# A change to a kernel

A Trainium2 kernel in raw Bass. Each change is traced through the code before it is run; then its result is given, and at the end why.

## The inputs

From the reference program:

~~~python
D_MODEL = 1024
BATCH = 1
SEQ = 256
DEPTH = 2
GRID_W = 64
CTX_LEN = 256
N_MIXERS = 4
D_FF = -(-8 * D_MODEL // (3 * 256)) * 256
DEEPNORM_ALPHA = (2 * DEPTH) ** 0.25
DEEPNORM_BETA = (8 * DEPTH) ** -0.25
LN_EPS = 1e-5
RMS_EPS = 1e-6
ROPE_BASE = 10000.0
CHUNK = 64
NEG_INF = -1e30
RET_HEADS = 4
RET_DK = D_MODEL // RET_HEADS
RET_DV = 2 * RET_DK
NA_HEADS = 16
NA_DH = D_MODEL // NA_HEADS
NA_WIN_ROWS = 8
NA_WIN_COLS = 16
NA_QBLOCK_W = 16
NA_BAND_W = NA_QBLOCK_W + NA_WIN_COLS
MLA_HEADS = 16
MLA_NOPE = 64
MLA_ROPE = 32
MLA_V = 64
MLA_Q_LORA = 512
MLA_KV_LORA = 256
MLA_QBLOCK = 128
HG_EXPAND = 128
HG_HEADS = D_MODEL // HG_EXPAND
HG_DI = D_MODEL // HG_HEADS
HG_FDIM = HG_HEADS * HG_EXPAND
DN_HEADS = 8
DN_HEAD_DIM = 128
DN_WIDTH = DN_HEADS * DN_HEAD_DIM
DN_CONV = 4
DN_CHUNK = 64
DA_HEADS = 12
DA_HEAD_DIM = 64
DA_WIDTH = DA_HEADS * DA_HEAD_DIM
DA_PATTERNS = ((128, 1), (512, 4), (2048, 16))
DA_BLOCK = 128
ALIBI_MAX_EXP = 8.0
D_FF_2 = 2816
N_ADA = 9
def setup_inputs(seed=0):
    out = dict(first_inputs(seed))
    for name, value in second_inputs(seed + 1).items():
        if name != "x":
            out[name + "_2"] = value
    return out
def setup_inputs(seed=0):
    import zlib
    import numpy as np
    out = dict(_drawn_inputs(seed))
    spreads = {}
    factors = {'ada_b': 5.332,
     'ln_g': 2.697,
     'na_rpb': 8.0,
     'ln_ffn1_2': 8.0,
     'ln_mix_2': 8.0,
     'ln_ffn2_2': 8.0,
     'a_log_2': 2.702,
     'dn_norm_2': 8.0,
     'final_norm_2': 2.832}
    for name, (base, spread) in spreads.items():
        noise = np.random.default_rng([zlib.crc32(name.encode()), seed]).standard_normal(out[name].shape)
        drawn = base * np.exp(spread * noise) if base else spread * noise
        out[name] = __import__('jax').numpy.asarray(drawn.astype(out[name].dtype))
    for name, factor in factors.items():
        out[name] = (out[name] * factor).astype(out[name].dtype)
    return out
~~~

## The kernel

This version passes the check below. Parts that the changes do not touch are left out, as marked.

~~~python
from contextlib import ExitStack, contextmanager
import numpy as np
import concourse.bass as bass
from concourse import mybir
F32 = mybir.dt.float32
F32R = mybir.dt.float32r
ALU = mybir.AluOpType
ACT = mybir.ActivationFunctionType
AX = mybir.AxisListType
P = 128
T = 256
D = 1024
KD = D // P
# ... lines 14 to 17 left out
RMS_EPS = 1e-6
RING = 4
SIDE1 = 768
# ... lines 21 to 23 left out
NA_H, NA_COLS, GRID = 16, 31, 64
DN_H = 8
DA_H, DA_DH = 12, 64
DA_W = DA_H * DA_DH
HALF = P // 2
NLEV = 7
TRI = 3 * P
IN_Z, IN_BA = 3 * D, 4 * D
# ... lines 32 to 36 left out
    ident = np.eye(P)
    ones = np.ones((P, P))
# ... lines 39 to 41 left out
    rows, cols = (t // GRID).astype(np.float32), (t % GRID).astype(np.float32)
# ... lines 43 to 62 left out
        row, col = (p % HALF)[:, None] >> j, np.arange(HALF)[None, :] >> j
        low = (row // 2 == col // 2) & (row % 2 == 1) & (col % 2 == 0)
# ... lines 65 to 69 left out
class Program:
    def __init__(self, nc, counted):
# ... lines 72 to 76 left out
        self.last = {}
        self.loops = []
        self.n_loops = 0
        self.eng = {"pe": nc.tensor, "dve": nc.vector, "act": nc.scalar, "pool": nc.gpsimd, "sp": nc.sync}
        for engine in ("pe", "dve", "act", "pool"):
            self.sem("done_" + engine, engine)
            self.last[engine] = ("done_" + engine,)
            self.sem("settled_" + engine)
        self.sem("settled_sp")
    def sem(self, name, owner=None):
        self.sems[name] = self.nc.alloc_semaphore(name)
        self.base[name] = 0
        self.owner[name] = owner
        return name
# ... lines 91 to 97 left out
    def now(self, engine):
        return [self.at(name) for name in self.last[engine]]
    def wait(self, engine, *values):
        for v in values:
            if v is not None and not (isinstance(v[1], int) and v[1] <= 0):
                self.eng[engine].wait_ge(self.sems[v[0]], v[1])
    def up(self, ins, name, n=1):
        ins.then_inc(self.sems[name], n)
        self.base[name] += n
        if self.owner[name]:
            self.last[self.owner[name]] = (name,)
        return self.at(name)
    def settle(self, engine):
        self.eng[engine].sem_inc(self.sems["settled_" + engine], 1)
# ... lines 112 to 116 left out
    def fence(self):
        now = {e: self.now(e) for e in self.last}
        for e in now:
            self.wait(e, *[v for o in now for v in now[o]])
# ... lines 121 to 124 left out
        before = dict(self.base)
# ... lines 126 to 140 left out
def build(nc, a, out, slopes, upto=99):
    p = Program(nc, slopes)
    V, S, G, TE, SY = nc.vector, nc.scalar, nc.gpsimd, nc.tensor, nc.sync
    fixed = ExitStack()
    def sb(stack, name, shape, dt=F32):
        return stack.enter_context(nc.sbuf_tensor(name, shape, dt))
# ... lines 147 to 153 left out
    sq = sb(fixed, "squares", [P, KD, T])
    table0 = sb(fixed, "ident_ones", [P, 2 * P])
    ident, ones = table0[:, 0:P], table0[:, P:2 * P]
    par = sb(fixed, "vectors", [P, 6, P])
    cact = sb(fixed, "silu_c", [P, 3 * KD])
    mods1 = sb(fixed, "modulation_1", [P, 2, 6 * KD, 2])
    mods2 = sb(fixed, "modulation_2", [P, 2, 9 * KD])
    cur = sb(fixed, "modulation_now", [P, 9 * KD])
# ... lines 162 to 166 left out
    banks = [nc.alloc_psum_tensor(f"bank{i}", [P, 512], F32) for i in range(8)]
    GB = [[banks[0], banks[1]], [banks[2], banks[3]]]
    AB = banks[4:8]
    arrived = [p.sem(f"weights_arrived{i}") for i in range(RING)]
    slot_read = [p.sem(f"slot_read{i}", "dve") for i in range(RING)]
    used = [p.sem(f"weights_used{i}", "pe") for i in range(2)]
    evac = [p.sem(f"evacuated{i}", "dve") for i in range(2)]
    vecs = p.sem("vectors_arrived")
    st = {"slot": 0, "pair": 0, "set": 0, "staged": [], "side": []}
    def load(parts):
# ... lines 177 to 182 stand in the diff
            tot = sum(x.shape[2] for x in parts)
            dst = raw[s][:, 0:kc * tot].rearrange("p (k c) -> p k c", k=kc)[:, :, off:off + c]
            p.up(SY.dma_start(dst, ap), arrived[s], 16)
            off += c
        return s, parts[0].shape[1] * off
    def stage(parts):
        s, n = load(parts)
        b = st["pair"]
        st["pair"] = 1 - b
        hi, lo, src = w_hi[b][:, 0:n], w_lo[b][:, 0:n], raw[s][:, 0:n]
        t = act(hi, src, ACT.Copy, after=[p.at(arrived[s]), p.at(used[b])])
        dve(V.tensor_tensor, lo, src, hi.bitcast(F32), ALU.subtract, after=[t], also=slot_read[s])
        st["staged"].append((s, b, parts[0].shape[1]))
    def slab(compute, evacuate, keep_set=False):
# ... lines 197 to 200 left out
        p.wait("pe", p.at(slot_read[s]), p.at(evac[i]))
        w = [x[b][:, :].rearrange("p (k c) -> p k c", k=kc) if kc * (SLOT // kc) == SLOT
             else x[b][:, 0:kc * (SLOT // kc)].rearrange("p (k c) -> p k c", k=kc) for x in (w_hi, w_lo)]
        last = compute(w, GB[i], b)
# ... lines 205 to 209 left out
    def wview(b, kc, c):
        return [x[b][:, 0:kc * c].rearrange("p (k c) -> p k c", k=kc) for x in (w_hi, w_lo)]
    def passes(out_, l, r, first, last):
        TE.matmul(out_, l[0], r[0], start=first, stop=False)
        TE.matmul(out_, l[0], r[1], start=False, stop=False)
        return TE.matmul(out_, l[1], r[0], start=False, stop=last)
    def feature_major(out_, w, c0, act_, toks, kc=KD, k0=0, first=True, last=True):
        for k in range(kc):
            m = passes(out_, [x[:, k, c0:c0 + P] for x in w], [x[:, k0 + k, toks] for x in act_],
                       first and k == 0, last and k == kc - 1)
        return m
    def token_major(out_, w, c0, c1, act_, tok0, kc=KD):
# ... lines 222 to 225 left out
    def stream(n, parts, one, m=RING, side=None):
# ... lines 227 to 243 left out
    def wv(ap):
        return ap.rearrange("(k p) n -> p k n", p=P)
    def cols(v, c0, n):
        return v[:, :, bass.ds(c0, n)]
# ... lines 248 to 275 left out
    x_in = p.sem("tokens_arrived")
    for g, srcs in enumerate(groups):
        r0 = 0
        for s_ in srcs:
            vector_load(rows[r0:r0 + s_.shape[0], g, :], s_)
            r0 += s_.shape[0]
    for half, src in enumerate((a["x"], a["ctx"])):
        p.up(SY.dma_start(tok[:, half, :, :], src[0].rearrange("(a p) n -> p a n", p=P)), x_in, 16)
    p.wait("pe", p.at(vecs))
    for g, srcs in enumerate(groups):
        r0 = sum(s_.shape[0] for s_ in srcs)
        t = p.do("pe", TE.transpose, AB[g % 4][:, 0:r0], rows[0:r0, g, :], ident[0:r0, 0:r0],
                 after=[*p.now("dve")] if g >= 4 else [])
        dve(V.tensor_copy, par[:, g, 0:r0], AB[g % 4][:, 0:r0], after=[t])
        if g == 0:
            act(cact[:, :], par[:, 0, 0:3 * KD], ACT.Silu, after=[*p.now("dve")])
    for e in ("dve", "act"):
# ... lines 293 to 299 stand in the diff
                st["set"] = 1 - i
                ws = raw[s][:, :].rearrange("p (k c) -> p k c", k=KD)
                p.wait("pe", p.at(arrived[s]), p.at(slot_read[(s - 2) % RING]))
                for k in range(KD):
                    m = TE.matmul(GB[i][0][0:2, 0:T], cact[:, k:k + KD + 1:KD], ws[:, k, :], start=k == 0,
                                  stop=k == KD - 1)
# ... lines 306 to 320 stand in the diff
    def side_steps(wk, c0, width, vec_cols):
        def step(k):
            i = k % 2
            buf = side_w[i][:, 0:width]
            p.wait("sp", p.at(side_read[i]))
            p.up(SY.dma_start(buf, wk[:, k, bass.ds(c0, width)]), side_in[i], 16)
            p.wait("dve", p.at(side_in[i]), *p.now("dve"), *p.now("pe") if k == 0 else [])
            for n, v in enumerate(vec_cols):
                acc, c = side_acc[:, n * width:(n + 1) * width], cact[:, v + k:v + k + 1]
                also = side_read[i] if n == len(vec_cols) - 1 else None
# ... lines 331 to 335 left out
    def side_finish(width, dst, bias):
        n = width // P
        bank, raised = GB[st["set"]][0], evac[st["set"]]
# ... lines 339 to 350 left out
    def rsqrt(dst, src, scale, eps, after):
        t = dve(V.tensor_scalar, dst, src, scale, eps, ALU.mult, ALU.add, after=after)
        t = act(dst, dst, ACT.Sqrt, after=[t])
        return dve(V.reciprocal, dst, dst, after=[t])
    def bc(x, n):
        return x.unsqueeze(1).broadcast_to([P, n, x.shape[1]])
    def layer_norm(hx, gcol, bcol):
# ... lines 358 to 360 left out
        for q in range(2):
            x = hx[:, 4 * q:4 * q + 4, :]
            t = dve(V.tensor_tensor, x, x, bc(stat[0][:, 0:T], 4), ALU.subtract, after=[t])
            t2 = act(sq[:, 4 * q:4 * q + 4, :], x, ACT.Square, after=[t], settled=True)
        p.wait("pe", t2)
# ... lines 366 to 377 left out
        return dve(V.tensor_tensor, lo, tmp, hi.bitcast(F32), ALU.subtract, after=[t, th])
    def split(x, hi, lo, after, settled=False):
        th = act(hi, x, ACT.Copy, after=after, settled=settled)
        return dve(V.tensor_tensor, lo, x, hi.bitcast(F32), ALU.subtract, after=[th])
    def feed_forward(gate_up, w_down, act_, out_one, side=None):
# ... lines 383 to 390 left out
                def compute(_, bank, __):
                    for c in range(2):
                        m = feature_major(bank[0][:, c * T:(c + 1) * T], w, c * P, act_, slice(0, T))
                    return m
                def evacuate(bank, t, raised):
                    t1 = act(gate[q][:, :], bank[0][:, 0:T], ACT.Silu, after=[t])
                    t2 = dve(V.tensor_tensor, prod[q][:, :], gate[q][:, :], bank[0][:, T:2 * T], ALU.mult,
                             after=[t1], also=raised)
                    hi, lo = (x[:, bass.ds(i, 1), :].rearrange("p a t -> p (a t)") for x in mid)
                    split(prod[q][:, :], hi, lo, [t2], settled=True)
# ... lines 401 to 406 left out
            def parts(i, j):
                return [cols(wd[j % 2], i * 2 * P + (j // 2) * P, P)]
# ... lines 409 to 415 left out
                    def compute(_, bank, __):
                        return feature_major(bank[0][:, (j // 2) * T:(j // 2 + 1) * T], w, 0, mid, slice(0, T),
                                             kc=HK, k0=(j % 2) * HK, first=j % 2 == 0, last=j % 2 == 1)
                    def evacuate(bank, t, raised):
                        out_one(i * 2, bank[0][:, 0:T], t, None)
                        out_one(i * 2 + 1, bank[0][:, T:2 * T], t, raised)
# ... lines 422 to 438 left out
    def nm():
        names[0] += 1
        return f"tmp{names[0]}"
    cosT, sinT, dist, colwin = t1tab[:, 0:T], t1tab[:, T:2 * T], t1tab[:, 2 * T:4 * T], t1tab[:, 4 * T:4 * T + GRID]
    tab_t = p.up(SY.dma_start(t1tab[:, :], a["table1"]), p.sem("table1_arrived"), 16)
    pad_d = nc.dram_tensor("rpb_padded", [NA_H, 7, 2 * GRID], F32)
    exp_d = nc.dram_tensor("rpb_expanded", [GRID, NA_H * 7, GRID], F32)
    bias_sem = p.sem("bias_tables")
    t = pool(G.memset, pad[:, :], 0.0)
    p.wait("pool", t)
    for hh in range(NA_H):
# ... lines 450 to 452 left out
    t = p.up(G.dma_start(pad_d[:, :, :].rearrange("h j c -> (h j) c"), pad[:, :]), bias_sem, 16)
    p.wait("pool", t)
    with p.loop(GRID) as c:
        p.up(G.dma_start(exp_d[bass.ds(c, 1), :, :].rearrange("o r c -> (o r) c"),
                         pad_d[:, :, bass.ds(GRID - 1 - c, GRID)].rearrange("h j c -> (h j) c")), bias_sem, 16)
    bias_t = p.at(bias_sem)
    p.wait("pe", p.at(x_in))
    for half in range(2):
        for tt in range(2):
# ... lines 462 to 472 left out
    def tail(layer, half, w13, w2, side=None):
# ... lines 474 to 476 left out
        with ExitStack() as f:
# ... lines 478 to 483 left out
            def out_one(c, psum, t, raised):
                hc = hx[:, bass.ds(c, 1), :].rearrange("p a t -> p (a t)")
                g_ = small[:, 0:1]
                t0 = dve(V.tensor_copy, g_, cur[:, bass.ds(c + 5 * KD, 1)], after=[*p.now("dve")])
                t0 = dve(V.tensor_scalar, hc, hc, ALPHA, None, ALU.mult)
                dve(V.scalar_tensor_tensor, hc, psum, g_, hc, ALU.mult, ALU.add, after=[t, t0], also=raised)
            w13v = wv(w13)
            feed_forward([w13v[:, :, 0:FF], w13v[:, :, FF:2 * FF]], wv(w2), af, out_one, side)
        layer_norm(hx, gb(C_LNG, 1), gb(C_LNB, 1))
        p.fence()
    def sb_half(half):
        return hb[:, bass.ds(half, 1), :, :].rearrange("p a k t -> p (a k) t")
    def modulation_of(layer, vec):
        t = dve(V.tensor_copy, cur[:, 0:6 * KD], mods1[:, layer, :, bass.ds(vec, 1)].rearrange("p c v -> p (c v)"),
                after=[*p.now("dve")])
        for c in (1, 4):
            t = dve(V.tensor_scalar, cur[:, c * KD:(c + 1) * KD], cur[:, c * KD:(c + 1) * KD], 1.0, None, ALU.add,
                    after=[t])
        return t
    def both_modulated(layer, am, tmp):
        for half in range(2):
            t = modulation_of(layer, half)
            p.wait("act", t)
            for k in range(KD):
                sl = slice(half * T, (half + 1) * T)
# ... lines 509 to 515 stand in the diff
        tmp = stat[1:3]
        both_modulated(0, am, [x[:, 0:T] for x in tmp])
        dve(V.memset, y[:, :, :], 0.0)
        lg = small[:, 8:16]
        t = act(lg, ret_dec[:, :], ACT.Exp, after=[p.at(vecs)])
        dve(V.tensor_scalar, lg, lg, -1.0, None, ALU.mult, after=[t])
        Pc = sb(f, "ret_probs_ctx", [P, 2, T])
        Pm = sb(f, "ret_probs", [P, 4, T])
        o = sb(f, "ret_out", [P, 4, 2 * T])
# ... lines 525 to 539 stand in the diff
                stage([cols(wi, hd * RET_DK, RET_DK)])
                for which, dst in enumerate((q, k_)):
                    nxt = [cols(wi, hd * RET_DK + D, RET_DK)] if which == 0 else \
                          [cols(wi, hd * RET_DV + 2 * D, T)]
                    stage(nxt)
                    w = wview(st["staged"][0][1], KD, T)
                    def compute(_, bank, __):
                        for c in range(2):
                            m = feature_major(bank[c][:, :], w, c * P, am, slice(0, 2 * T))
                        return m
                    def evacuate(bank, t, raised):
# ... lines 551 to 553 left out
                        A, B = tmp[0], tmp[1]
                        t1 = dve(V.tensor_tensor, A[:, 0:T], x1, cosT, ALU.mult, after=[t, tab_t, *p.now("dve"), *p.now("act")])
                        t1 = dve(V.tensor_tensor, A[:, T:2 * T], x2, sinT, ALU.mult)
                        t1 = dve(V.tensor_tensor, B[:, 0:T], x1, sinT, ALU.mult)
                        t1 = dve(V.tensor_tensor, B[:, T:2 * T], x2, cosT, ALU.mult)
# ... lines 559 to 562 left out
                for j in range(2):
# ... lines 564 to 568 left out
                    def compute(_, bank, __):
                        for tt in range(4):
                            m = token_major(bank[tt // 2][:, (tt % 2) * T:(tt % 2 + 1) * T], w, 0, T, am, tt * P)
                        return m
                    def evacuate(bank, t, raised):
                        for c in range(2):
                            dve(V.tensor_copy, v[:, 2 * c:2 * c + 2, j * T:(j + 1) * T],
                                bank[c][:, :].rearrange("p (a n) -> p a n", a=2), after=[t],
                                also=raised if c else None)
# ... lines 578 to 582 left out
                A, B = tmp[0][:, :], tmp[1][:, :]
# ... lines 584 to 623 left out
                p.wait("pe", t2)
# ... lines 625 to 627 left out
            with ExitStack() as g2:
# ... lines 629 to 631 left out
                for j in range(2):
                    stage([cols(wi, hd * RET_DV + (4 * D + T), T)] if j == 0 else [cols(wo_h, 0, T)])
                    w = wview(st["staged"][0][1], KD, T)
                    def compute(_, bank, __):
                        for c in range(2):
                            m = feature_major(bank[c][:, :], w, c * P, am, slice(0, 2 * T))
                        return m
                    def evacuate(bank, t, raised):
                        for c in range(2):
                            A = tmp[c][:, :]
# ... lines 642 to 652 left out
                    def compute(_, bank, __):
                        for c in range(2):
                            m = feature_major(bank[c][:, :], w, c * P, z, slice(0, 2 * T), kc=4)
                        return m
                    def evacuate(bank, t, raised):
                        for c in range(2):
                            yc = y[:, 2 * j + c, :]
                            dve(V.tensor_tensor, yc, yc, bank[c][:, :], ALU.add, after=[t],
                                also=raised if c else None)
# ... lines 662 to 665 left out
        for half in range(2):
# ... lines 667 to 672 left out
    def dump(src):
        with ExitStack() as f:
            rows_out = [sb(f, nm(), [P, D]) for _ in range(2)]
            for tt in range(2):
# ... lines 677 to 682 left out
                p.wait("sp", t)
                p.up(SY.dma_start(out[0, tt * P:(tt + 1) * P, :], rows_out[tt][:, :]), stored, 16)
            p.wait("sp", p.at(stored))
            p.wait("pool", p.at(bias_sem))
    stored = p.sem("stored")
# ... lines 688 to 692 left out
        st["side"] = side_steps(wv(a["ada_w_2"][layer]), block * SW, SW, (2 * KD,))
# ... lines 694 to 700 left out
    def attention(pairs, parts, project, bias_of, bias_done, scores, chunks, probs, transposed, value_pair, values, dst,
                  side=None):
        def one_pair(n, even, ahead, further):
# ... lines 704 to 706 left out
            p.wait("pe", p.at(evac[st["set"] ^ 1]), p.at(bias_done))
# ... lines 708 to 741 left out
            for e in range(2):
                p.wait("pe", *tT[2 * e:2 * e + 2], p.at(raised))
# ... lines 744 to 769 left out
    with ExitStack() as f:
# ... lines 771 to 775 left out
        k_ = sb(f, nm(), [P, 2 * T])
# ... lines 777 to 784 left out
            def compute(_, bank, __):
                for tt in range(4):
                    m = token_major(bank[tt // 2][:, (tt % 2) * T:(tt % 2 + 1) * T], w, 0, T, am, tt * P)
                return m
            def evacuate(bank, t, raised):
                for c in range(2):
                    dve(V.tensor_copy, v[:, 2 * c:2 * c + 2, bass.ds(i * T, T)],
                        bank[c][:, :].rearrange("p (a n) -> p a n", a=2), after=[t], also=raised if c else None)
            slab(compute, evacuate)
        stream(4, lambda i: [cols(wq, i * T + 2 * D, T)], values)
        u_sem = p.sem("na_bias_arrived")
        u_done = p.sem("na_bias_ready", "pool")
        p.wait("pool", bias_t)
        ex = exp_d[:, :, :].rearrange("c (g e j) k -> g c e j k", g=NA_H // 2, e=2)
        def na_bias(n, free):
            p.wait("pool", *free)
            for half in range(2):
                for e in range(2):
                    src = ex[bass.ds(n, 1), :, e, 1 - half:7 - half, :].rearrange("g c j k -> c (g j) k")
                    p.up(G.dma_start(U[half * GRID:(half + 1) * GRID, e, :, :], src), u_sem, 16)
            u = U[:, :, :, :].rearrange("p e j k -> p (e j) k")
            pool(G.tensor_tensor, out=u, in0=u, in1=bc(colwin, 12), op=ALU.add, after=[p.at(u_sem), tab_t], also=u_done)
        def na_project(n):
            w = wview(st["staged"][0][1], KD, T)
            def compute(_, bank, __):
                feature_major(bank[0][:, 0:T], w, 0, am, slice(0, T))
                return feature_major(bank[1][:, :], w, P, am, slice(0, 2 * T))
            def evacuate(bank, t, raised):
                t1 = act(k_[:, :], bank[1][:, :], ACT.Copy, after=[t])
                dve(V.tensor_scalar, q[:, :], bank[0][:, 0:T], (D // NA_H) ** -0.5, None, ALU.mult, after=[t, t1],
                    also=raised)
# ... lines 816 to 833 left out
        dve(V.tensor_scalar, hx, hx, ALPHA, None, ALU.mult, after=[*p.now("dve")])
        p.wait("dve", *p.now("dve"))
        p.wait("pe", *p.now("dve"))
        def residual(src, wvw, kc, hx, gate_cols, scale=None):
            def one(i):
                w = wview(st["staged"][0][1], kc, T)
                def compute(_, bank, __):
                    for c in range(2):
                        m = feature_major(bank[0][:, c * T:(c + 1) * T], w, c * P, src, slice(0, T), kc=kc)
                    return m
# ... lines 844 to 864 left out
    p.wait("sp", *[v for e in p.last for v in p.now(e)])
    tab2 = p.up(SY.dma_start(t2tab[:, :], a["table2"]), p.sem("table2_arrived"), 16)
# ... lines 867 to 871 left out
    da_dist, da_lnc, gt_m, le_m, incl, strict = (take(n) for n in (TRI, TRI, P, T, TRI, TRI))
# ... lines 873 to 884 left out
    cw_l = sb(b2, "conv_now", [P, 4, 3, DN_H])
# ... lines 886 to 892 left out
    def normed(hx, j, am, tmp):
        t = rms_scale(hx, stat[0][:, 0:T])
        t = dve(V.tensor_tensor, sq[:, :, :], hx, bc(stat[0][:, 0:T], KD), ALU.mult, after=[t, *p.now("pe")])
        for k in range(KD):
            sh, sc = cur[:, 3 * j * KD + k:3 * j * KD + k + 1], cur[:, (3 * j + 1) * KD + k:(3 * j + 1) * KD + k + 1]
# ... lines 898 to 901 left out
    def macaron(l, j, wg, wu, wd):
        with ExitStack() as f:
            am = [sb(f, nm(), [P, KD, T], F32R) for _ in range(2)]
            tmp = [sb(f, nm(), [P, T]) for _ in range(2)]
            normed(h, j, am, tmp)
            def out_one(c, psum, t, raised):
                hc = h[:, bass.ds(c, 1), :].rearrange("p a t -> p (a t)")
                g_ = small[:, 0:1]
                t0 = dve(V.tensor_copy, g_, cur[:, bass.ds(c + (3 * j + 2) * KD, 1)], after=[*p.now("dve")])
                dve(V.scalar_tensor_tensor, hc, psum, g_, hc, ALU.mult, ALU.add, after=[t, t0], also=raised)
# ... lines 912 to 917 stand in the diff
            u = [sb(f, nm(), [P, KD, T], F32R) for _ in range(2)]
            tmp = [sb(f, nm(), [P, T]) for _ in range(2)]
            ya = sb(f, "branch_a", [P, KD, T])
            zo = sb(f, "dn_gate_out", [P, DN_H, T])
            beta = sb(f, "beta", [P, 2, DN_H])
            gdec = sb(f, "log_decay", [P, 2, DN_H])
            rk = sb(f, "key_scale", [P, 2, 2, DN_H])
            rqb = sb(f, "query_scale_beta", [P, 2, 2, DN_H])
            normed(h, 1, u, tmp)
            wi = lv(a["w_in_2"], l)
# ... lines 928 to 930 left out
            def compute(_, bank, __):
                for tt in range(2):
                    m = token_major(bank[0][:, tt * 16:(tt + 1) * 16], wba, 0, 16, u, tt * P)
                return m
            def evacuate(bank, t, raised):
                dve(V.tensor_copy, ba[:, :, :].rearrange("p a n -> p (a n)"), bank[0][:, 0:32], after=[t], also=raised)
# ... lines 937 to 958 left out
            with ExitStack() as f2:
                vb = sb(f2, "dn_v_beta", [P, DN_H, 2, P])
                MT = sb(f2, "dn_m_t", [P, DN_H, TRI])
                Aqk = sb(f2, "dn_qk", [P, DN_H, TRI])
                with ExitStack() as f3:
                    qa = sb(f3, "dn_q", [P, DN_H, T])
                    ka = sb(f3, "dn_k", [P, DN_H, T])
# ... lines 966 to 1069 stand in the diff
                    XTc = sb(f3, "inv_tiles_t", [P, 2, DN_H, HALF])
                    Y = [sb(f3, nm(), [P, DN_H, HALF]) for _ in range(2)]
                    fl = lambda x: x.rearrange("p a t -> p (a t)")
                    rows_of = [slice(0, HALF), slice(HALF, P)]
                    blk = [slice(i * HALF, (i + 1) * HALF) for i in range(DN_H)]
                    def each_tile(bank, lhs, rhs):
                        p.settle("pe")
# ... lines 1077 to 1091 left out
                    for j in range(1, NLEV - 1):
                        ty = []
                        for tt in range(2):
# ... lines 1095 to 1097 left out
                            ty.append(dve(V.tensor_tensor, Y[tt][:, :, :], AB[2 * tt][:, :].rearrange("p (a n) -> p a n", a=DN_H),
                                          bc(lev[j], DN_H), ALU.mult, after=[t]))
                        for tt in range(2):
                            p.wait("pe", ty[tt])
                            t1 = each_tile(AB[2 * tt + 1], lambda i, r_: XTc[r_, tt, i, :], lambda i, r_: Y[tt][r_, i, :])
                            t2 = each_tile(banks[2 * tt], lambda i, r_: Y[tt][r_, i, :], lambda i, r_: XTc[r_, tt, i, :])
                            x, xt = fl(Xc[:, tt]), fl(XTc[:, tt])
# ... lines 1105 to 1111 stand in the diff
                        for i in range(DN_H):
                            m = TE.matmul(AB[2 * tt][low, blk[i]], MT[top, i, tt * T + HALF:tt * T + P], Xc[top, tt, i, :],
                                          start=True, stop=True)
                        t = p.up(m, "done_pe")
                        ty[tt] = act(fl(Y[tt])[low, :], AB[2 * tt][low, :], ACT.Copy, after=[t])
                        for r_ in rows_of:
                            dve(V.tensor_copy, XT[r_, tt, :, r_], XTc[r_, tt], after=[joined[tt]])
# ... lines 1119 to 1129 left out
                    for gi in range(2):
                        h0 = 4 * gi
# ... lines 1132 to 1155 left out
                        for i in range(2):
                            s2_ = sq[:, 2 * i:2 * i + 2, :].rearrange("p a t -> p (a t)")
                            t1 = act(s2_, AB[2 + i][:, :], ACT.Square, after=[t])
                            p.wait("pe", t1)
# ... lines 1160 to 1170 left out
                    def compute(_, bank, __):
                        for c in range(2):
                            m = feature_major(bank[0][:, c * T:(c + 1) * T], w, c * P, src, slice(0, T), kc=kc)
                        return m
                    def evacuate(bank, t, raised):
                        dve(V.tensor_copy, dst[:, 2 * i:2 * i + 2, :].rearrange("p a t -> p (a t)"), bank[0][:, :],
                            after=[t], also=raised)
# ... lines 1178 to 1198 left out
                    def compute(_, bank, __):
                        for tt in range(2):
                            m = token_major(bank[0][:, tt * T:(tt + 1) * T], w, 0, T, u, tt * P)
                        return m
                    def evacuate(bank, t, raised):
                        dve(V.tensor_copy, v[:, :, i * T:(i + 1) * T], bank[0][:, :].rearrange("p (a n) -> p a n", a=2),
                            after=[t], also=raised)
# ... lines 1206 to 1214 left out
                    def compute(_, bank, __):
                        for c in range(2):
                            m = feature_major(bank[c][:, 0:T], w, c * P, u, slice(0, T))
                        return m
                    def evacuate(bank, t, raised):
                        t1 = act(qk[:, 1, :], bank[1][:, 0:T], ACT.Copy, after=[t])
                        dve(V.tensor_scalar, qk[:, 0, :], bank[0][:, 0:T], DA_DH ** -0.5, None, ALU.mult, after=[t, t1],
                            also=raised)
# ... lines 1223 to 1246 left out
                    def compute(_, bank, __):
                        for c in range(2):
                            m = feature_major(bank[0][:, c * T:(c + 1) * T], w, c * P, u, slice(0, T))
                        return m
# ... lines 1251 to 1263 left out
                    def compute(_, bank, __):
                        for c in range(2):
                            m = feature_major(bank[0][:, c * T:(c + 1) * T], w, c * P, mg, slice(0, T))
                        return m
# ... lines 1268 to 1318 left out
    for _ in range(2):
# ... lines 1320 to 1323 left out
~~~

## The check

Each version is built for the chip and then run in the instruction-level simulator with its race detector on. The run must end, and the outputs must be finite and agree with the reference within bounds. A version can fail by a data race, a semaphore race, a deadlock, NaN or inf, wrong values, a read of memory that it has not written, or a refusal by the build. The simulator fills memory that was never written with NaN and refuses most reads of bytes that still belong to an earlier tile.

## Change 1, to the kernel above

~~~diff
--- before.py
+++ after.py
@@ -177,6 +177,8 @@
         s = st["slot"]
         st["slot"] = (s + 1) % RING
         p.wait("sp", p.at(slot_read[s]))
+        if p.loops:
+            p.settle("sp")
         off = 0
         for ap in parts:
             kc, c = ap.shape[1], ap.shape[2]
@@ -293,7 +295,7 @@
         p.wait(e, p.at(vecs))
     def ada_first(wk, dst, bias):
         with ExitStack() as f:
-            row = sb(f, "modulation_rows", [2, 6 * D])
+            row = sb(f, "modulation_rows", [2, 2 * D])
             def one(n):
                 s, _ = load([cols(wk, n * T, T)])
                 i = st["set"]
@@ -306,15 +308,15 @@
                 t = p.up(m, "done_pe")
                 dve(V.tensor_copy, row[:, bass.ds(n * T, T)], GB[i][0][0:2, 0:T], after=[t], also=slot_read[s])
             p.wait("pe", *p.now("act"))
-            with p.loop(6 * KD // 2 // RING) as i:
+            with p.loop(2 * KD // 2 // RING) as i:
                 for j in range(RING):
                     one(i * RING + j)
             p.wait("pe", *p.now("dve"))
-            for n in range(6 * KD):
+            for n in range(2 * KD):
                 m = TE.transpose(AB[0][:, 2 * n:2 * n + 2], row[:, n * P:(n + 1) * P], ident[0:2, 0:2])
             t = p.up(m, "done_pe")
-            dve(V.tensor_tensor, dst, AB[0][:, 0:12 * KD].rearrange("p (n v) -> p n v", v=2),
-                bias.unsqueeze(2).broadcast_to([P, 6 * KD, 2]), ALU.add, after=[t])
+            dve(V.tensor_tensor, dst, AB[0][:, 0:4 * KD].rearrange("p (n v) -> p n v", v=2),
+                bias.unsqueeze(2).broadcast_to([P, 2 * KD, 2]), ALU.add, after=[t])
             p.fence()
     side_in = [p.sem(f"side_arrived{i}") for i in range(2)]
     side_read = [p.sem(f"side_read{i}", "dve") for i in range(2)]
@@ -509,7 +511,7 @@
                 split_affine(hb[:, half, k, :], cur[:, KD + k:KD + k + 1], cur[:, k:k + 1],
                              am[0][:, k, sl], am[1][:, k, sl], tmp[k % 2][:, :], [t])
             p.fence()
-    ada_first(wv(a["ada_w"][0]), mods1[:, 0, :, :], par[:, 1, 0:6 * KD])
+    ada_first(wv(a["ada_w"][0]), mods1[:, 0, 0:2 * KD, :], par[:, 1, 0:2 * KD])
     with ExitStack() as f:
         am = [sb(f, nm(), [P, KD, 2 * T], F32R) for _ in range(2)]
         y = sb(f, "mixer_out", [P, KD, 2 * T])
@@ -525,15 +527,18 @@
         p.fence()
         wi = wv(a["ret_w_in"])
         with p.loop(RET_H) as hd:
-            nq = SIDE1 // P
-            for g_ in range(2):
-                s_ = side_steps(wv(a["ada_w"][1]), (hd * 2 + g_) * SIDE1, SIDE1, (0, KD))
-                st["side"] += [lambda x=x, y=y: (x(), y()) for x, y in zip(s_[::2], s_[1::2])]
-                end = lambda g_=g_: side_finish(
-                    SIDE1, [mods1[:, 1, bass.ds((hd * 2 + g_) * nq, nq), v_:v_ + 1].rearrange("p n v -> p (n v)")
-                            for v_ in range(2)], par[:, 1, bass.ds((hd * 2 + g_) * nq + 6 * KD, nq)])
-                if g_ == 0:
-                    st["side"].append(end)
+            end = None
+            for layer, width, c0 in ((1, SIDE1, 0), (1, SIDE1, 0), (0, D // 2, 2 * KD), (0, D // 2, 2 * KD)):
+                g_ = len(st["side"]) // 2 % 2
+                nq = width // P
+                chunk = (hd * 2 + g_) * nq + c0
+                steps = side_steps(wv(a["ada_w"][layer]), chunk * P, width, (0, KD))
+                if end:
+                    steps[0] = lambda end=end, x=steps[0]: (end(), x())
+                st["side"] += [lambda x=steps[i:i + 4]: [y() for y in x] for i in (0, 4)]
+                end = lambda layer=layer, width=width, chunk=chunk, nq=nq: side_finish(
+                    width, [mods1[:, layer, bass.ds(chunk, nq), v_:v_ + 1].rearrange("p n v -> p (n v)")
+                            for v_ in range(2)], par[:, 1, bass.ds(chunk + 6 * KD * layer, nq)])
             with ExitStack() as g1:
                 q, k_ = (h[:, 4 * i:4 * i + 4, :].rearrange("p (c a) t -> p c (a t)", a=2) for i in range(2))
                 v = sb(g1, nm(), [P, 4, RET_DV])
@@ -912,6 +917,9 @@
             feed_forward([lv(wg, l), lv(wu, l)], lv(wd, l), am, out_one)
             p.fence()
     KB = DA_W // P
+    conv_read = [p.sem(n, "act") for n in ("conv_qk_read", "conv_v_read")]
+    prep_a, prep_d = p.sem("head_qk_ready", "act"), p.sem("head_steps_ready", "dve")
+    head_done = [p.sem(f"head_done{b}", "dve") for b in range(2)]
     da_done = p.sem("da_bias_ready", "dve")
     def mixer(l):
         with ExitStack() as f:
@@ -966,104 +974,134 @@
                     with ExitStack() as f4:
                         cin = sb(f4, "conv_in", [P, 3, T + 3])
                         cy = sb(f4, "conv_out", [P, 3, T])
-                        vf = sb(f4, "dn_v", [P, T])
                         cw = sb(f4, "taps", [P, 4, 3])
                         dve(V.memset, cin[:, :, 0:3], 0.0)
                         p.fence()
-                        with p.loop(DN_H) as hd:
-                            stage([cols(wi, hd * P, P), cols(wi, hd * P + D, P)])
-                            stage([cols(wi, hd * P + 2 * D, P), cols(wi, hd * P + IN_Z, P)])
-                            dve(V.tensor_copy, cw[:, :, :], cw_l[:, :, :, bass.ds(hd, 1)].rearrange("p j x h -> p j (x h)"))
-                            for j in range(2):
-                                w = wview(st["staged"][0][1], KD, T)
-                                def compute(_, bank, __):
-                                    for c in range(2):
-                                        m = feature_major(bank[0][:, c * T:(c + 1) * T], w, c * P, u, slice(0, T))
-                                    return m
-                                def evacuate(bank, t, raised):
-                                    if j == 0:
-                                        dve(V.tensor_copy, cin[:, 0:2, 3:], bank[0][:, :].rearrange("p (a t) -> p a t", a=2),
-                                            after=[t], also=raised)
+                        row = lambda x, hd: x[:, bass.ds(hd, 1), 0:T].rearrange("p a t -> p (a t)")
+                        def parts(hd, j):
+                            c = (2 * D, IN_Z) if j else (0, D)
+                            return [cols(wi, hd * P + c[0], P), cols(wi, hd * P + c[1], P)]
+                        def convolve(xs, t, reader, raised=None):
+                            for jj in range(4):
+                                for x in xs:
+                                    src, tap = cin[:, x, jj:jj + T], cw[:, jj, x:x + 1]
+                                    if jj == 0:
+                                        t1 = dve(V.tensor_scalar, cy[:, x, :], src, tap, None, ALU.mult, after=[*t, reader],
+                                                 also=raised)
                                     else:
-                                        t1 = act(zo[:, bass.ds(hd, 1), :].rearrange("p a t -> p (a t)"),
-                                                 bank[0][:, T:2 * T], ACT.Silu, after=[t], settled=True)
-                                        dve(V.tensor_copy, cin[:, 2, 3:], bank[0][:, 0:T], after=[t, t1], also=raised)
-                                slab(compute, evacuate)
-                                for x in ((0, 1) if j == 0 else (2,)):
-                                    t = dve(V.tensor_scalar, cy[:, x, :], cin[:, x, 0:T], cw[:, 0, x:x + 1], None, ALU.mult,
-                                            after=[*p.now("dve")])
-                                    for jj in range(1, 4):
-                                        t = dve(V.scalar_tensor_tensor, cy[:, x, :], cin[:, x, jj:jj + T],
-                                                cw[:, jj, x:x + 1], cy[:, x, :], ALU.mult, ALU.add, after=[t])
-                            act(qa[:, bass.ds(hd, 1), :].rearrange("p a t -> p (a t)"), cy[:, 0, :], ACT.Silu, after=[t], settled=True)
-                            act(ka[:, bass.ds(hd, 1), :].rearrange("p a t -> p (a t)"), cy[:, 1, :], ACT.Silu)
-                            t = act(vf[:, :], cy[:, 2, :], ACT.Silu)
-                            p.wait("pe", t)
-                            for tt in range(2):
-                                m = TE.transpose(AB[0][:, tt * P:(tt + 1) * P], vf[:, tt * P:(tt + 1) * P], ident)
-                            t = p.up(m, "done_pe")
-                            t = dve(V.tensor_copy, vb[:, bass.ds(hd, 1), :, :].rearrange("p a b n -> p (a b) n"),
-                                    AB[0][:, 0:T].rearrange("p (a n) -> p a n", a=2), after=[t])
-                            p.fence()
-                    for tt in range(2):
-                        x = vb[:, :, tt, :]
-                        t = dve(V.tensor_tensor, x, x, beta[:, tt, :].unsqueeze(2).broadcast_to([P, DN_H, P]), ALU.mult)
+                                        t1 = dve(V.scalar_tensor_tensor, cy[:, x, :], src, tap, cy[:, x, :], ALU.mult,
+                                                 ALU.add, after=[tt_[x]])
+                                    tt_[x] = t1
+                        tt_ = {}
+                        def one(hd, j):
+                            w = wview(st["staged"][0][1], KD, T)
+                            def compute(_, bank, __):
+                                for c in range(2):
+                                    m = feature_major(bank[c][:, 0:T], w, c * P, u, slice(0, T))
+                                return m
+                            def evacuate(bank, t, raised):
+                                silu = lambda dst, src, after, **k_: act(dst, src, ACT.Silu, after=after, settled=True, **k_)
+                                if j == 0:
+                                    t1 = dve(V.tensor_copy, cw[:, :, :],
+                                             cw_l[:, :, :, bass.ds(hd, 1)].rearrange("p j x h -> p j (x h)"))
+                                    dve(V.tensor_copy, cin[:, 0, 3:], bank[0][:, 0:T], after=[t])
+                                    t2 = dve(V.tensor_copy, cin[:, 1, 3:], bank[1][:, 0:T], also=raised)
+                                    convolve((0, 1), [t1, t2], p.at(conv_read[0]))
+                                    silu(row(qa, hd), cy[:, 0, :], [tt_[1]])
+                                    silu(row(ka, hd), cy[:, 1, :], [], also=conv_read[0])
+                                else:
+                                    t2 = dve(V.tensor_copy, cin[:, 2, 3:], bank[0][:, 0:T], after=[t])
+                                    t1 = silu(row(zo, hd), bank[1][:, 0:T], [t])
+                                    convolve((2,), [t1, t2], p.at(conv_read[1]), raised)
+                                    silu(row(Aqk, hd), cy[:, 2, :], [tt_[2]], also=conv_read[1])
+                            slab(compute, evacuate)
+                        def two_heads(i, last):
+                            for j in range(4):
+                                if j < 3:
+                                    stage(parts(i * 2 + (j + 1) // 2, (j + 1) % 2))
+                                elif not last:
+                                    stage(parts(i * 2 + 2, 0))
+                                one(i * 2 + j // 2, j % 2)
+                        stage(parts(0, 0))
+                        with p.loop(DN_H // 2 - 1) as i:
+                            two_heads(i, False)
+                        two_heads(DN_H // 2 - 1, True)
+                    p.wait("pe", *p.now("act"))
+                    for n in range(4):
+                        tt, h0 = n // 2, (n % 2) * 4
+                        for i in range(4):
+                            m = TE.transpose(AB[n][:, i * P:(i + 1) * P], Aqk[:, h0 + i, tt * P:(tt + 1) * P], ident)
+                        t = p.up(m, "done_pe")
+                        dve(V.tensor_tensor, vb[:, h0:h0 + 4, tt, :], AB[n][:, :].rearrange("p (a n) -> p a n", a=4),
+                            beta[:, tt, h0:h0 + 4].unsqueeze(2).broadcast_to([P, 4, P]), ALU.mult, after=[t])
                     for n, src in enumerate((qa, ka)):
-                        t = act(sq[:, :, :], src[:, :, :], ACT.Square, after=[*p.now("pe")])
+                        t = act(sq[:, :, :], src[:, :, :], ACT.Square, after=[*p.now("pe"), *p.now("act")])
                         p.wait("pe", t)
                         for tt in range(2):
                             for hh in range(DN_H):
                                 c = (n * 2 + tt) * DN_H + hh
-                                m = TE.matmul(AB[0][:, c:c + 1], sq[:, hh, tt * P:(tt + 1) * P], ones[:, 0:1],
+                                m = TE.matmul(banks[0][:, c:c + 1], sq[:, hh, tt * P:(tt + 1) * P], ones[:, 0:1],
                                               start=True, stop=True)
                         t = p.up(m, "done_pe")
                     fl4 = lambda x: x.rearrange("p a b n -> p (a b n)")
-                    t = rsqrt(fl4(rk[:, :, :, :]), AB[0][:, 0:4 * DN_H], 1.0, RMS_EPS, [t])
+                    t = rsqrt(fl4(rk[:, :, :, :]), banks[0][:, 0:4 * DN_H], 1.0, RMS_EPS, [t])
                     dve(V.tensor_scalar, rqb[:, 0, :, :], rk[:, 0, :, :], P ** -0.5, None, ALU.mult, after=[t])
                     dve(V.tensor_tensor, rqb[:, 1, :, :], rk[:, 1, :, :], beta[:, :, :], ALU.mult, after=[t])
                     p.fence()
                     with ExitStack() as f4:
-                        G0 = sb(f4, "decay_steps", [P, TRI])
-                        E = sb(f4, "decay_exp", [P, TRI])
-                        Eb = [sb(f4, nm(), [P, TRI]) for _ in range(2)]
-                        sc = sb(f4, "head_scalars", [P, 2, 4])
-                        qh = sb(f4, nm(), [P, 2, T])
-                        with p.loop(DN_H) as hd:
-                            one_h = bass.ds(hd, 1)
-                            dve(V.tensor_copy, sc[:, :, 0:1], gdec[:, :, one_h])
-                            dve(V.tensor_copy, sc[:, :, 1:2], rk[:, 1, :, one_h])
-                            dve(V.tensor_copy, sc[:, :, 2:3], rqb[:, 0, :, one_h])
-                            t = dve(V.tensor_copy, sc[:, :, 3:4], rqb[:, 1, :, one_h])
-                            act(qh[:, 0, :], qa[:, one_h, :].rearrange("p a t -> p (a t)"), ACT.Copy, settled=True)
-                            act(qh[:, 1, :], ka[:, one_h, :].rearrange("p a t -> p (a t)"), ACT.Copy)
-                            dve(V.tensor_scalar, G0[:, 0:T], le_m, sc[:, 0, 0:1], None, ALU.mult, after=[t])
-                            t = dve(V.tensor_scalar, G0[:, T:TRI], le_m[:, 0:P], sc[:, 1, 0:1], None, ALU.mult)
-                            p.wait("pe", t)
-                            TE.matmul(AB[0][:, 0:T], gt_m, G0[:, 0:T], start=True, stop=False)
-                            TE.matmul(AB[0][:, P:T], ones, G0[:, T:TRI], start=False, stop=True)
-                            m = TE.matmul(AB[0][:, T:TRI], gt_m, G0[:, T:TRI], start=True, stop=True)
+                        two_of = lambda name, shape: [sb(f4, f"{name}{b}", shape) for b in range(2)]
+                        G0, E = two_of("decay_steps", [P, TRI]), two_of("decay_exp", [P, TRI])
+                        Eb = [two_of(f"decay_masked{n}", [P, TRI]) for n in range(2)]
+                        sc = two_of("head_scalars", [P, 2, 4])
+                        qh = two_of("head_qk", [P, 2, T])
+                        bank_of = [AB, banks[0:4]]
+                        def prepare(hd, b):
+                            one_h, free = bass.ds(hd, 1), p.at(head_done[b])
+                            for n, x in enumerate((gdec[:, :, one_h], rk[:, 1, :, one_h], rqb[:, 0, :, one_h],
+                                                   rqb[:, 1, :, one_h])):
+                                t = dve(V.tensor_copy, sc[b][:, :, n:n + 1], x, after=[free])
+                            act(qh[b][:, 0, :], qa[:, one_h, :].rearrange("p a t -> p (a t)"), ACT.Copy, after=[free],
+                                settled=True)
+                            act(qh[b][:, 1, :], ka[:, one_h, :].rearrange("p a t -> p (a t)"), ACT.Copy, also=prep_a)
+                            dve(V.tensor_scalar, G0[b][:, 0:T], le_m, sc[b][:, 0, 0:1], None, ALU.mult, after=[t])
+                            dve(V.tensor_scalar, G0[b][:, T:TRI], le_m[:, 0:P], sc[b][:, 1, 0:1], None, ALU.mult, also=prep_d)
+                        def one_head(hd, b, last):
+                            one_h, bank = bass.ds(hd, 1), bank_of[b]
+                            p.wait("pe", p.at(prep_d), p.at(head_done[b]))
+                            TE.matmul(bank[0][:, 0:T], gt_m, G0[b][:, 0:T], start=True, stop=False)
+                            TE.matmul(bank[0][:, P:T], ones, G0[b][:, T:TRI], start=False, stop=True)
+                            m = TE.matmul(bank[0][:, T:TRI], gt_m, G0[b][:, T:TRI], start=True, stop=True)
                             tD = p.up(m, "done_pe")
                             for n in range(2):
                                 for tt in range(2):
-                                    m = TE.matmul(AB[1][:, (2 * n + tt) * P:(2 * n + tt + 1) * P],
-                                                  sc[:, tt, 2 + n:3 + n].broadcast_to([P, P]), ident, start=True, stop=True)
-                            p.wait("pe", *p.now("act"))
-                            kk = qh[:, 1, :]
-                            for n, bank in ((0, AB[2]), (1, AB[3])):
-                                TE.matmul(bank[:, 0:T], kk[:, 0:P], qh[:, n, :], start=True, stop=True)
-                                m = TE.matmul(bank[:, T:TRI], kk[:, P:T], qh[:, n, P:T], start=True, stop=True)
+                                    m = TE.matmul(bank[1][:, (2 * n + tt) * P:(2 * n + tt + 1) * P],
+                                                  sc[b][:, tt, 2 + n:3 + n].broadcast_to([P, P]), ident, start=True, stop=True)
+                            p.wait("pe", p.at(prep_a))
+                            kk = qh[b][:, 1, :]
+                            for n in range(2):
+                                TE.matmul(bank[2 + n][:, 0:T], kk[:, 0:P], qh[b][:, n, :], start=True, stop=True)
+                                m = TE.matmul(bank[2 + n][:, T:TRI], kk[:, P:T], qh[b][:, n, P:T], start=True, stop=True)
                             tK = p.up(m, "done_pe")
-                            t = act(E[:, :], AB[0][:, 0:TRI], ACT.Exp, after=[tD])
+                            if not last:
+                                prepare(hd + 1, 1 - b)
+                            t = act(E[b][:, :], bank[0][:, 0:TRI], ACT.Exp, after=[tD])
                             for n, mask in ((0, incl), (1, strict)):
-                                dst = Aqk if n == 0 else MT
-                                t1 = pool(G.tensor_tensor, out=Eb[n][:, :], in0=E[:, :], in1=mask, op=ALU.mult, after=[t])
-                                fac = AB[1][:, n * T:(n + 1) * T]
-                                t2 = dve(V.tensor_tensor, Eb[n][:, 0:T], Eb[n][:, 0:T], fac, ALU.mult, after=[t1, tK])
-                                t2 = dve(V.tensor_tensor, Eb[n][:, T:TRI], Eb[n][:, T:TRI], fac[:, P:T], ALU.mult)
+                                dst, Em = (Aqk, MT)[n], Eb[n][b]
+                                t1 = pool(G.tensor_tensor, out=Em[:, :], in0=E[b][:, :], in1=mask, op=ALU.mult, after=[t])
+                                fac = bank[1][:, n * T:(n + 1) * T]
+                                dve(V.tensor_tensor, Em[:, 0:T], Em[:, 0:T], fac, ALU.mult, after=[t1, tK])
+                                t2 = dve(V.tensor_tensor, Em[:, T:TRI], Em[:, T:TRI], fac[:, P:T], ALU.mult)
                                 for tt, s_ in ((0, slice(0, T)), (1, slice(T, TRI))):
                                     dve(V.scalar_tensor_tensor, dst[:, one_h, s_].rearrange("p a t -> p (a t)"),
-                                        AB[2 + n][:, s_], sc[:, tt, 1:2], Eb[n][:, s_], ALU.mult, ALU.mult, after=[t2])
-                            p.fence()
+                                        bank[2 + n][:, s_], sc[b][:, tt, 1:2], Em[:, s_], ALU.mult, ALU.mult, after=[t2],
+                                        also=head_done[b] if n and tt else None)
+                        prepare(0, 0)
+                        with p.loop(DN_H // 2 - 1) as i:
+                            for b in range(2):
+                                one_head(i * 2 + b, b, False)
+                        for b in range(2):
+                            one_head(DN_H - 2 + b, b, b == 1)
+                        p.fence()
                 with ExitStack() as f3:
                     XT = sb(f3, "inv_t", [P, 2, DN_H, P])
                     Xc = sb(f3, "inv_tiles", [P, 2, DN_H, HALF])
@@ -1105,7 +1143,7 @@
                             dve(V.tensor_tensor, x, x, AB[2 * tt + 1][:, :], ALU.subtract, after=[t1])
                             joined[tt] = dve(V.tensor_tensor, xt, xt, banks[2 * tt][:, :], ALU.subtract, after=[t2])
                     top, low = rows_of
-                    t = pool(G.memset, XT[low, :, :, 0:HALF], 0.0)
+                    t = pool(G.memset, XT[low, :, :, 0:HALF], 0.0, settled=True)
                     for tt in range(2):
                         p.wait("pe", joined[tt])
                         p.settle("pe")
~~~

### Trace

1. Hunks in order.
- `load`: `p.settle("sp")` inside loops; `settled_sp`.
- `ada_first`: `row` shrinks to `[2, 2*D]`, loop 6 to 2 trips, 16 transposes into `AB[0]`.
- Its call fills only `mods1[:, 0, 0:16, :]`.
- Retention loop: side work gains layer 0 chunks 16..47; `mods1`, `par[:, 1]`, `st["side"]`.
- New semaphores `conv_read`, `prep_a`, `prep_d`, `head_done`.
- Conv loop: fences removed, `vf` replaced by rows of `Aqk`, `bank[0]`/`bank[1]`, transposes into `AB[0..3]`, norms into `banks[0]`.
- Head loop double-buffered over `AB` and `banks[0:4]`.
- `XT` memset gains `settled=True`.

2. `ada_first` shapes. Trips are `2*8//2//4 = 2`, times RING 4 gives n = 0..7, each 256 columns: 2048 = width of `row`. Transposes n = 0..15 fill `AB[0][:, 0:32]`, and `4*KD = 32` is read as `[P, 16, 2]`, matching `mods1[:, 0, 0:16, :]` and `par[:, 1, 0:16]`. The shapes agree.

3. Side work indices. `g_ = len(st["side"]) // 2 % 2` grows by two entries per tuple: 0, 1, 0, 1, if the list starts empty. Layer 1: nq = 6, chunks `(hd*2+g_)*6` cover 0..47 for RET_HEADS = 4. Layer 0: nq = 4, chunks 16 + `(hd*2+g_)*4` cover 16..47. Bias index `chunk + 48*layer` stays below 96. `x=steps[i:i + 4]` is bound after `steps[0]` is replaced, and `end` is bound by default argument. The old code queued 4 + 1 + 4 = 9 entries, the new code 8. The consumer of `st["side"]` and the call of the final `end` are left out.

4. Who reads `mods1[:, 0]` first? Directly after the call stands `both_modulated(0, am, [x[:, 0:T] for x in tmp])`, before `p.loop(RET_H)`. It calls `modulation_of(layer, half)`, which the diff does not touch:
`dve(V.tensor_copy, cur[:, 0:6 * KD], mods1[:, layer, :, bass.ds(vec, 1)]...)`.
For layer 0, vec 0 this reads chunks 0..47 of `mods1[:, 0]`.

5. Who has written those bytes by then? `mods1` is allocated in `fixed`, and no printed line clears it. The old call `ada_first(..., mods1[:, 0, :, :], ...)` wrote all 48 chunks. The new call writes chunks 0..15. Chunks 16..47 are written only by `side_finish(width, [mods1[:, layer, bass.ds(chunk, nq), ...` inside the retention loop, later in program order. So the copy reads 32 unwritten columns per partition, for both halves, on every schedule.

6. What follows from that read? The copy puts the unwritten content in `cur[:, 16:48]`. The next lines run `for c in (1, 4)`: `tensor_scalar` adds 1.0 to `cur[:, 8:16]` (written) and to `cur[:, 32:40]`, which came from unwritten chunks 32..39. Do those columns reach `am`? `split_affine` takes `cur[:, KD + k]` and `cur[:, k]`, columns 0..15 only, so `am` is clean. The stale columns would be replaced by a later `modulation_of` call; the lines after the retention loop are left out. Whether the fault shows as a refused read or as NaN turns on the history of the bytes: `mods1` sits in the first allocations, so no earlier tile owned them, and the simulator fills never-written memory with NaN. The access itself is a read of memory the kernel has not written, which the check lists as a failure, and it precedes any NaN arithmetic.

7. Conv loop, staging. `stage(parts(0, 0))` precedes the loop. For i = 0: j = 0 stages (0,1), runs (0,0); j = 1 stages (1,0), runs (0,1); j = 2 stages (1,1), runs (1,0); j = 3 stages (2,0), runs (1,1). Four stages per trip return the slot (RING 4), pair and set to their start. Trips i = 0..2, then `two_heads(3, True)` covers heads 6 and 7 and stages nothing beyond. 16 stages meet 16 slabs.

8. Conv hazards. Can `cy[:, x]` be overwritten while ScalarE still reads the previous head? The `jj == 0` write waits on `reader = p.at(conv_read[...])`, raised by the last `silu` of that group; the Trainium skill, PSUM — Partial Sum Buffer, states that the ScalarE and VectorE queues are strict FIFO. Same-engine read after write: `cw` (t1) and `cin[:, 1]` (t2) are waited through `after=[*t, reader]`, and `cin[:, 0]` is copied before t2 on that queue. For j = 1, `raised` fires on the `jj == 0` op, which waits t1 (ScalarE's read of `bank[1]`) and t2 (VectorE's read of `bank[0]`); the two engines read different banks. t1 of the j = 0 case and the value returned by an op with `also=` depend on `dve`, whose body is left out.

9. Is `cw` rewritten under a reader? The copy at j = 0 of head 1 follows the `scalar_tensor_tensor` ops of head 0 on VectorE, with the last of them reading `cw[:, 3, 2:3]`, and carries no `after`. How `dve` and the detector treat this same-engine write after read is not printed; it stays an open risk, far later than step 4.

10. `Aqk` as staging. `row(Aqk, hd)` takes columns 0:256 of 384, written for all eight heads before `p.wait("pe", *p.now("act"))`; that value is `conv_read[1]`, the last one ScalarE raised. Four transposes of 128 columns fill each `AB[n]`. The `sq` rewrite waits on `p.now("pe")` and `p.now("act")`. The norm matmuls into `banks[0]` follow slabs whose evacuation precedes the last `silu`, which PE waited for. `p.fence()` closes the block before `Aqk` is overwritten.

11. Head loop. `prepare(0, 0)` raises `prep_d` and `prep_a` to 1; `one_head(0, 0)` waits on both. `prepare(hd+1, 1-b)` waits `head_done[1-b]`, the last VectorE op of head hd-1, which follows PE's reads of `G0`, `sc`, `qh` through tK. `E[b]` is rewritten after tD, which follows `head_done[b]`, itself after both pool reads through t1. GpSimd touches SBUF only. ScalarE reads `bank[0]`, VectorE `bank[1..3]` after tK. The group on `bank[0][:, 0:T]` stops before the second `start=True`. Heads 0..7 are covered and no `prepare(8)` is issued. This block closes on `head_done`.

12. The `settled` additions in `load` and on the `XT` memset act on `settled_sp` and the pool counterpart; no printed line waits on either.

13. Weighing. The read in `modulation_of(0, 0)` of `mods1[:, 0, 16:48]` is certain on every schedule and comes before all other changed code except `ada_first`. NaN in `cur[:, 32:40]` follows it; the possible `cw` ordering issue comes much later. Since those columns do not feed `am`, a pass remains possible if the read goes unflagged. The forecast is a failure by reading memory not yet written.

Verdict before the run: it reads memory that it has not written, or goes out of bounds (chance of passing: 33 in 100).

### Result

The version read memory that it had not written, or went out of bounds.

~~~text
RuntimeError: Attempt to read data for sbuf tensor modulation_1 (id: 19) accessed memory that's partially uninitialized
~~~

## Trying a fix

Steps 4 and 5 found this fault. The message's `modulation_1` is `mods1`, partially uninitialized because `mods1[:, 0, 16:48, :]` is unwritten when `both_modulated(0, ...)` copies all 48 chunks. That call needs a copy of only the shift and scale chunks 0..15, since the side work must fill the others later.

~~~diff
--- before.py
+++ after.py
@@ -496,14 +496,14 @@
     def sb_half(half):
         return hb[:, bass.ds(half, 1), :, :].rearrange("p a k t -> p (a k) t")
-    def modulation_of(layer, vec):
-        t = dve(V.tensor_copy, cur[:, 0:6 * KD], mods1[:, layer, :, bass.ds(vec, 1)].rearrange("p c v -> p (c v)"),
-                after=[*p.now("dve")])
-        for c in (1, 4):
+    def modulation_of(layer, vec, n=6):
+        t = dve(V.tensor_copy, cur[:, 0:n * KD],
+                mods1[:, layer, 0:n * KD, bass.ds(vec, 1)].rearrange("p c v -> p (c v)"), after=[*p.now("dve")])
+        for c in [c_ for c_ in (1, 4) if c_ < n]:
             t = dve(V.tensor_scalar, cur[:, c * KD:(c + 1) * KD], cur[:, c * KD:(c + 1) * KD], 1.0, None, ALU.add,
                     after=[t])
         return t
-    def both_modulated(layer, am, tmp):
+    def both_modulated(layer, am, tmp, n=6):
         for half in range(2):
-            t = modulation_of(layer, half)
+            t = modulation_of(layer, half, n)
             p.wait("act", t)
             for k in range(KD):
@@ -517,5 +517,5 @@
         y = sb(f, "mixer_out", [P, KD, 2 * T])
         tmp = stat[1:3]
-        both_modulated(0, am, [x[:, 0:T] for x in tmp])
+        both_modulated(0, am, [x[:, 0:T] for x in tmp], 2)
         dve(V.memset, y[:, :, :], 0.0)
         lg = small[:, 8:16]
~~~

With `n` = 2 the early copy reads exactly the 16 chunks that `ada_first` wrote, and `split_affine` uses only those columns of `cur`. Other callers keep all 48. The code after the retention loop likely calls `modulation_of` again for each half, when chunks 16..47 are written. The larger risk is a fault hidden so far: the regrouped side work, the unfenced convolution or the doubled head buffers. Those waits mostly trace well, so a pass is favoured. Chance of passing: 73 in 100.

The patched version passed the check.

The pass confirms that the refused copy was the fault, and that nothing behind it fails the check; the patched version was not run on a chip. The patch cures it: the early copy stops at the bytes written so far. It gives up no overlap and no part of the change. That later readers call `modulation_of` again for each half was a guess at left-out lines, which the pass supports without showing them.

## Why change 1 failed

The deciding rule is the check's own: a `tensor_copy` that reads memory the kernel has not written fails the version, whether or not the values are used afterwards. Before the change, the single call `ada_first(..., mods1[:, 0, :, :], ...)` filled every chunk of layer 0 ahead of the first `modulation_of`, so that helper could copy the whole row in safety.

On a chip (not run) the stale values would land in `cur[:, 16:48]`, which `both_modulated` does not use. The patched version leaves those columns unfilled at this point too and still matches the reference, so likely only the checker objects.

The trace in hindsight. Steps 4 and 5 decided it, and they hold. Step 6 was wrong that the choice between a refused read and NaN turns on whether an earlier tile owned the bytes: the read is refused because the bytes are uninitialized. The result settles the doubt of steps 6 and 13: the read is refused at once, so no NaN reaches `cur[:, 32:40]` and it does not go unflagged. The `cw` rewrite of step 9 stands unchanged in the patched version, and the detector accepts it: it is ordered by waits, since the `silu` of `cy[:, 2, :]` waits for `tt_[2]`, and in the next `stage` VectorE waits for a later ScalarE copy before it rewrites `cw`. Steps 3, 8 and 9 rested on left-out lines: the consumer of `st["side"]` and the body of `dve`. Step 3 assumed an empty side list at loop entry.

To carry over. When a change fills only part of a tensor early and defers the rest, list every reader that runs before the deferred write, unchanged helpers included, and compare its slice with the bytes written so far.
